# A change to a kernel

A Trainium2 kernel in raw Bass. Each change is traced through the code before it is run; then its result is given, and at the end why.

## The inputs

From the reference program:

~~~python
D_MODEL = 1024
BATCH = 1
SEQ = 512
DEPTH = 1
CHUNK = 64
HEAD_DIM = 64
N_HEADS_SB = 8
N_HEADS_CA = 8
D_SB = N_HEADS_SB * HEAD_DIM
D_CA = N_HEADS_CA * HEAD_DIM
D_MIX = D_SB + D_CA
QUERY_BLOCK = 128
LEFT_CHUNKS = 8
BAND = (LEFT_CHUNKS + 1) * CHUNK
REL_CLIP = 128
N_GROUPS = 4
EXPERTS_PER_GROUP = 8
TOP_K = 2
D_EXPERT = 256
LN_EPS = 1e-5
DEEPNORM_ALPHA = (2.0 * DEPTH) ** 0.25
DEEPNORM_BETA = (8.0 * DEPTH) ** -0.25
kernel_name = "hybrid_stickbreak_chunkrel_hmoe_deepnorm"
_drawn_inputs = setup_inputs
def setup_inputs(seed: int = 0) -> dict:
    key = jax.random.key(seed)
    ks = jax.random.split(key, 16)
    f32 = jnp.float32
    d = D_MODEL
    x = jax.random.normal(ks[0], (BATCH, SEQ, d), f32)
    w_in = jax.random.normal(ks[1], (DEPTH, d, 3 * D_SB + 3 * D_CA), f32) * d ** -0.5
    col_scale = jnp.concatenate([
        jnp.ones((2 * D_SB,), f32), jnp.full((D_SB,), DEEPNORM_BETA, f32),
        jnp.ones((2 * D_CA,), f32), jnp.full((D_CA,), DEEPNORM_BETA, f32)])
    w_in = w_in * col_scale
    w_out = jax.random.normal(ks[2], (DEPTH, D_MIX, d), f32) * D_MIX ** -0.5 * DEEPNORM_BETA
    rel_bias = jax.random.normal(ks[3], (DEPTH, N_HEADS_CA, 2 * REL_CLIP + 1), f32) * 0.1
    ln1_g = 1.0 + 0.01 * jax.random.normal(ks[4], (DEPTH, d), f32)
    ln1_b = 0.01 * jax.random.normal(ks[5], (DEPTH, d), f32)
    w_group = jax.random.normal(ks[6], (DEPTH, d, N_GROUPS), f32) * d ** -0.5
    b_group = 0.01 * jax.random.normal(ks[7], (DEPTH, N_GROUPS), f32)
    w_expert = jax.random.normal(ks[8], (DEPTH, N_GROUPS, d, EXPERTS_PER_GROUP), f32) * d ** -0.5
    b_expert = 0.01 * jax.random.normal(ks[9], (DEPTH, N_GROUPS, EXPERTS_PER_GROUP), f32)
    eshape = (DEPTH, N_GROUPS, EXPERTS_PER_GROUP)
    w_gate = jax.random.normal(ks[10], eshape + (d, D_EXPERT), f32) * d ** -0.5
    w_up = jax.random.normal(ks[11], eshape + (d, D_EXPERT), f32) * d ** -0.5 * DEEPNORM_BETA
    w_down = jax.random.normal(ks[12], eshape + (D_EXPERT, d), f32) * D_EXPERT ** -0.5 * DEEPNORM_BETA
    ln2_g = 1.0 + 0.01 * jax.random.normal(ks[13], (DEPTH, d), f32)
    ln2_b = 0.01 * jax.random.normal(ks[14], (DEPTH, d), f32)
    return {"x": x, "w_in": w_in, "w_out": w_out, "rel_bias": rel_bias,
            "ln1_g": ln1_g, "ln1_b": ln1_b, "w_group": w_group, "b_group": b_group,
            "w_expert": w_expert, "b_expert": b_expert, "w_gate": w_gate, "w_up": w_up,
            "w_down": w_down, "ln2_g": ln2_g, "ln2_b": ln2_b}
def setup_inputs(seed=0):
    import zlib
    import numpy as np
    out = dict(_drawn_inputs(seed))
    spreads = {}
    factors = {'rel_bias': 8.0,
     'ln1_g': 4.53,
     'ln1_b': 4.153,
     'b_group': 8.0,
     'b_expert': 8.0,
     'ln2_g': 5.481,
     'ln2_b': 5.744}
    for name, (base, spread) in spreads.items():
        noise = np.random.default_rng([zlib.crc32(name.encode()), seed]).standard_normal(out[name].shape)
        drawn = base * np.exp(spread * noise) if base else spread * noise
        out[name] = __import__('jax').numpy.asarray(drawn.astype(out[name].dtype))
    for name, factor in factors.items():
        out[name] = (out[name] * factor).astype(out[name].dtype)
    return out
~~~

## The kernel

This version passes the check below. Parts that the changes do not touch are left out, as marked.

~~~python
from contextlib import ExitStack
import concourse.bass as bass
from concourse import mybir
F32 = mybir.dt.float32
F32R = mybir.dt.float32r
BF16 = mybir.dt.bfloat16
I32 = mybir.dt.int32
ALU = mybir.AluOpType
ACT = mybir.ActivationFunctionType
AX = mybir.AxisListType
P = 128
NEG = -1e30
# ... lines 13 to 16 left out
def build(nc, x, w_in, w_out, rel_bias, ln1_g, ln1_b, w_group, b_group, w_expert, b_expert,
          w_gate, w_up, w_down, ln2_g, ln2_b, out):
    DEPTH, D, _ = w_in.shape
    S = x.shape[1]
    T = S // P
    KD = D // P
# ... lines 23 to 26 left out
    HEADS_CA = rel_bias.shape[1]
    REL = rel_bias.shape[2]
    CLIP = REL // 2
    G = w_group.shape[2]
    EG = w_expert.shape[3]
    E = G * EG
    F = w_gate.shape[4]
    FB = F // P
    ALPHA = (2.0 * DEPTH) ** 0.25
    SCALE = DH ** -0.5
    SLOTS = 64
# ... lines 38 to 52 left out
    with ExitStack() as ctx:
        base = (nc.sbuf_base + 63) // 64 * 64
        top = [base]
        def at(name, shape, dt, offset):
            return nc.alloc_sbuf_tensor_at(name, shape, dt, offset=offset)
# ... lines 58 to 61 left out
            return (n + 31) // 32 * 32
        def sb(name, shape, dt=F32):
            t = at(name, shape, dt, top[0])
            top[0] += size(shape, dt)
            return t
        def sem(name):
            return ctx.enter_context(nc.semaphore(name))
        hx = sb("hx", [P, T, D])
        gain_off = top[0]
        gain = sb("gain", [P, D])
# ... lines 72 to 77 stand in the diff
        nmean = sb("nmean", [P, 2 * T])
        row_sq = sb("row_sq", [P, 2 * T])
        std = sb("std", [P, 2 * T])
        rstd = sb("rstd", [P, 2 * T])
# ... lines 82 to 87 stand in the diff
        idx_get = sb("idx_get", [SLOTS, XES], I32)
        idx_put = sb("idx_put", [SLOTS, 2], I32)
        iota_i = sb("iota_i", [P, SLOTS], I32)
        iota_f = sb("iota_f", [P, SLOTS])
        iota_big = sb("iota_big", [P, EG])
        before = sb("before", [P, P], BF16)
        ones = sb("ones", [P, P], BF16)
        ids_i = sb("ids_i", [P, 2, T, 2], I32)
        ids_f = sb("ids_f", [P, 2, T, 2])
        ids_at = sb("ids_at", [P, 2 * T, 2, E])
        logit = sb("logit", [P, T, G + E])
        gmax = sb("gmax", [P, T])
        gdif = sb("gdif", [P, T, G])
        gexp = sb("gexp", [P, T, G])
# ... lines 102 to 106 left out
        gone = sb("gone", [P, T, G])
        picked = sb("picked", [P, T, G, EG])
# ... lines 109 to 120 left out
        ranked = at("ranked", [P, 2, T, E], F32, y_rows_off)
# ... lines 122 to 129 left out
        arena = (top[0] + 63) // 64 * 64
        top[0] = arena
# ... lines 132 to 134 left out
        bias = sb("bias", [P, HEADS_CA, S])
# ... lines 136 to 146 left out
        mask_off = top[0]
        yT_hi = sb("yT_hi", [P, KD, S], F32R)
        yT_lo = sb("yT_lo", [P, KD, S], F32R)
        arena_end = top[0]
        causal_off = top[0]
        causal = sb("causal", [P, S])
        at_rank = at("at_rank", [P, 2 * T, SLOTS], F32, causal_off)
        line = at("line", [HEADS_CA, LINE], F32, mask_off)
        rb = at("rb", [HEADS_CA, REL], F32, mask_off + 4096)
        assert top[0] <= nc.sbuf_usable_end, (top[0], nc.sbuf_usable_end)
        SLOT = (2 * KD * F + FB * D) * 4
        gate_w, up_w, down_w = [], [], []
        for r in range(RING):
            o = arena + r * SLOT
            gate_w.append(at(f"gate_w{r}", [P, KD, F], F32, o))
            up_w.append(at(f"up_w{r}", [P, KD, F], F32, o + KD * F * 4))
            down_w.append(at(f"down_w{r}", [P, FB, D], F32, o + 2 * KD * F * 4))
        last_slot = arena + (RING - 1) * SLOT
        gain2 = at("gain2", [P, D], F32, last_slot)
        shift2 = at("shift2", [P, D], F32, last_slot + D * 4)
        xe_off = arena + RING * SLOT
        xe = at("xe", [SLOTS, XES, D], F32, xe_off)
        top[0] = xe_off + XES * D * 4
        silu_g = sb("silu_g", [P, 2, F])
        hid = sb("hid", [SLOTS, 2, F])
        hidT = sb("hidT", [P, 2, FB, SLOTS])
        assert top[0] <= nc.sbuf_usable_end
        hT = at("hT", [P, KD, S], F32, arena_end - KD * S * 4)
        first_y = at("first_y", [P, T, D], F32, arena)
        second_y = at("second_y", [P, T, D], F32, arena + T * D * 4)
        bank = ctx.enter_context(nc.psum_tensor("bank", [P, 8, 512], F32))
        SC = bank[:, 0:2, :]
        TR = [bank[:, 2, :], bank[:, 3, :]]
        PQ, PK = bank[:, 4, :], bank[:, 5, :]
        PV = bank[:, 6, :]
        YT = bank[:, 7, :]
        XE = bank[:, 6, :].rearrange("p (c s) -> p c s", c=KD)
        GATE = [bank[0:SLOTS, 4 + i, 0:F] for i in range(2)]
        UP = [bank[SLOTS:2 * SLOTS, 4 + i, 0:F] for i in range(2)]
        HT = [bank[:, 2 + i, 0:FB * SLOTS].rearrange("p (b s) -> p b s", b=FB) for i in range(2)]
        DN = [[bank[j * SLOTS:(j + 1) * SLOTS, i, :] for j in range(2)] for i in range(2)]
# ... lines 188 to 201 left out
        s_abs = sem("s_abs"); s_exp = sem("s_exp"); s_ln = sem("s_ln"); s_relu = sem("s_relu")
        s_scan = sem("s_scan"); s_wlog = sem("s_wlog")
        s_p = sem("s_p")
        s_mx = sem("s_mx"); s_nmx = sem("s_nmx"); s_inv = sem("s_inv")
        s_tr = [sem("s_tr0"), sem("s_tr1")]
        s_wT = [sem("s_wT0"), sem("s_wT1")]
        s_pv = [sem("s_pv0"), sem("s_pv1")]
        s_y = sem("s_y"); s_yt = sem("s_yt"); s_yTh = sem("s_yTh"); s_yTl = sem("s_yTl")
        s_mix = sem("s_mix")
# ... lines 211 to 216 stand in the diff
        s_onehot = sem("s_onehot"); s_rank = sem("s_rank"); s_passes = sem("s_passes")
        s_slots = sem("s_slots"); s_empty = sem("s_empty"); s_lower = sem("s_lower"); s_slotted = sem("s_slotted"); s_idx = sem("s_idx")
        s_xe0 = sem("s_xe0")
        s_gate_w = [sem(f"s_gate_w{r}") for r in range(RING)]
        s_up_w = [sem(f"s_up_w{r}") for r in range(RING)]
        s_down_w = [sem(f"s_down_w{r}") for r in range(RING)]
        s_gidx = sem("s_gidx"); s_pidx = sem("s_pidx")
        s_get = [sem(f"s_get{a}") for a in range(XES)]
        s_xeT = sem("s_xeT"); s_xeTs = sem("s_xeTs")
# ... lines 226 to 230 left out
        s_scaled = sem("s_scaled")
# ... lines 232 to 252 left out
        def _(sp):
            for t in range(T):
                sp.dma_start(hx[:, t, :], x_v[:, t, :]).then_inc(s_x[t], 16)
# ... lines 256 to 259 left out
            for n in range(CHUNKS_V):
# ... lines 261 to 266 left out
                if n == 4:
                    sp.wait_ge(s_line, 2)
                    sp.dma_start(line_dram, line[:, :].unsqueeze(1).broadcast_to([HEADS_CA, P, LINE])).then_inc(s_line_out, 16)
                if n == 6:
                    sp.wait_ge(s_line_out, 16)
                    sp.dma_start(bias[:, :, :], bass.AP(line_dram.tensor, P - 1, [[LINE - 1, P], [P * LINE, HEADS_CA], [1, S]])
                                 ).then_inc(s_bias, 16)
            for first_col, first_pair, pairs in ((0, 0, PAIRS_SB), (3 * D_SB, PAIRS_SB, PAIRS - PAIRS_SB)):
                with sp.Fori(0, pairs) as i:
                    for j in range(2):
                        chunk_free(FIRST_QK + 2 * first_pair + j + 2 * i)
                        sp.nop(nofuse=True)
                        src = w_in_v[:, :, ds(first_col + (1 - j) * D_SB + P * i, P)]
                        sp.dma_start(raw[:, j, :].rearrange("p (c m) -> p c m", c=KD), src).then_inc(s_raw[j], 16)
# ... lines 281 to 286 stand in the diff
                        sp.dma_start(w_route[:, :, 0:G], w_group[0].rearrange("(p c) g -> p c g", p=P)
                                     ).then_inc(s_rw, 16)
                        for g in range(G):
                            sp.dma_start(w_route[:, :, G + g * EG:G + (g + 1) * EG],
                                         w_expert[0, g].rearrange("(p c) e -> p c e", p=P)).then_inc(s_rw, 16)
            def expert_matrix(r, e, which):
                one = slice(e, e + 1) if isinstance(e, int) else ds(e, 1)
                if which == 0:
                    sp.dma_start(gate_w[r][:, :, :].rearrange("p c f -> p (c f)"),
# ... lines 296 to 319 left out
            for t in range(T):
                sp.wait_ge(s_h, t + 1)
                sp.dma_start(h_v[:, t, :], hx[:, t, :]).then_inc(s_hst, 16)
# ... lines 323 to 343 left out
            sp.dma_start(gain2[:, :], everywhere(ln2_g[0], D)).then_inc(s_vec2, 16)
            sp.dma_start(shift2[:, :], everywhere(ln2_b[0], D)).then_inc(s_vec2, 16)
            sp.wait_ge(s_passes, 1)
            n_passes = sp.value_load(passes_i[0:1, 0:1], min_val=0, max_val=S // SLOTS)
# ... lines 348 to 359 left out
            for t in range(T):
                if t < T - 1:
                    sp.wait_ge(s_h, T + t + 1)
                else:
                    sp.wait_ge(s_last, 1)
                sp.dma_start(out_v[:, t, :], hx[:, t, :]).then_inc(s_out, 16)
            sp.wait_ge(s_out, 16 * T)
        @block.gpsimd
        def _(pool):
            pool.memset(ident[:, :], 0.0).then_inc(s_ident, 1)
            pool.wait_ge(s_ident, 1)
            pool.affine_select(out=ident[:, :], in_=ident[:, :], compare_op=ALU.not_equal, fill=1.0, base=0,
                               pattern=[[-1, P]], channel_multiplier=1).then_inc(s_ident, 1)
            pool.memset(causal[:, :], 0.0).then_inc(s_mask, 1)
            pool.wait_ge(s_mask, 1)
# ... lines 375 to 380 stand in the diff
            pool.memset(eps[:, :], LN_EPS).then_inc(s_const, 1)
            pool.wait_ge(s_const, 5)
            pool.affine_select(out=before[:, :], in_=ones[:, :], compare_op=ALU.is_gt, fill=0.0, base=0,
                               pattern=[[1, P]], channel_multiplier=-1).then_inc(s_const, 1)
            def low_part(n, slot):
                pool.wait_ge(s_hi, n + 1)
                nc.gpsimd.tensor_tensor(w_lo[:, slot, :], raw[:, slot, :], w_hi[:, slot, :].bitcast(F32),
                                        ALU.subtract).then_inc(s_lo, 1)
            for n in range(FIRST_QK + 4):
# ... lines 390 to 395 left out
                pool.nop(nofuse=True)
                nc.gpsimd.tensor_scalar(R[:, :, 0:W[b]], Z[:, b % 2, :, 0:W[b]], 0.0, None,
                                        ALU.max).then_inc(s_relu, 1)
            with pool.Fori(0, PAIRS_SB) as i:
                relu(i, 0)
                relu(i, 1)
                low_part(FIRST_QK + 4 + 2 * i, 0)
                relu(i, 2)
                relu(i, 3)
# ... lines 405 to 417 stand in the diff
            pool.wait_ge(s_idx, 1)
            pool.wait_ge(s_xe0, 1)
            def get(a, n, e):
                nc.gpsimd.tensor_copy(idx_get[:, a:a + 1], idx_all[:, 0, ds(e, 1)]).then_inc(s_gidx, 1)
                pool.wait_ge(s_gidx, n + 1)
                pool.nop(nofuse=True)
                pool.indirect_dma_start(
                    out=xe[:, a, :], out_offset=None, in_=h_dram,
                    in_offset=bass.IndirectOffsetOnAxis(ap=idx_get[:, a:a + 1], axis=0), bounds_check=S - 1,
                    oob_is_err=False).then_inc(s_get[a], 16)
            def put(q, n, e):
# ... lines 429 to 433 left out
                pool.indirect_dma_start(
                    out=y_dram, out_offset=bass.IndirectOffsetOnAxis(ap=idx_put[:, q:q + 1], axis=0),
                    in_=y_rows[0:SLOTS, q, :], in_offset=None, bounds_check=2 * S - 1,
# ... lines 437 to 461 left out
            n_passes = pool.value_load(passes_i[0:1, 0:1], min_val=0, max_val=S // SLOTS)
# ... lines 463 to 465 left out
                    pool.nop(nofuse=True)
                    with pool.Fori(0, E) as e:
                        n = E * ps + e
                        get(0, n, e)
                        put(0, n, e)
                        pool.wait_ge(s_put[0], 16 * n + (16 - 8 * E))
                        pool.nop(nofuse=True)
            with pool.Else():
                pool.nop(nofuse=True)
# ... lines 475 to 481 stand in the diff
            act.sem_inc(s_wlog, CREDIT_WLOG)
            act.sem_inc(s_scan, CREDIT_SCAN)
            for h in range(2):
                act.sem_inc(s_tr[h], CREDIT_TR)
                act.sem_inc(s_wT[h], CREDIT_WT)
                act.sem_inc(s_pv[h], CREDIT_PV)
            act.sem_inc(s_y, 1)
            act.sem_inc(s_z, CREDIT_Z)
            act.sem_inc(s_yt, 1)
            act.sem_inc(s_yTl, 1)
            def high_part(n, slot, use, used=None):
# ... lines 493 to 496 left out
                nc.scalar.activation(w_hi[:, slot, :], raw[:, slot, :], ACT.Copy).then_inc(s_hi, 1)
            def turned_x(c):
                act.wait_ge(s_xT, c + 1)
                nc.scalar.activation(xT_hi[:, c, :], bank[:, c, :], ACT.Copy).then_inc(s_xTh, 1)
# ... lines 501 to 511 left out
            for b in (4, 0, 2, 6):
                nc.scalar.activation(values[:, b % 4, (b // 4) * D_SB:(b // 4 + 1) * D_SB], bank[:, b, :],
                                     ACT.Copy).then_inc(s_vout_a, 1)
                if b == 4:
                    high_part(FIRST_QK + 1, 1, FIRST_QK // 2, (s_vused, CHUNKS_V))
            def k_high(i):
# ... lines 518 to 520 left out
                for h in range(2):
                    for half in range(2):
                        ins = nc.scalar.activation(k_hi[half * DH:(half + 1) * DH, h, :],
                                                   PK[h * DH:(h + 1) * DH, :], ACT.Copy)
                    ins.then_inc(s_khi, 1)
            def q_high(i):
                act.wait_ge(s_pq, i + 1)
                for h in range(2):
                    own = slice(h * DH, (h + 1) * DH)
                    ins = nc.scalar.activation(q_both[own, h, :], PQ[own, :], ACT.Copy, scale=SCALE)
# ... lines 531 to 535 left out
            def weights_out(i, o, h=0):
# ... lines 537 to 539 left out
                nc.scalar.activation(wT[:, h, 0:W[b]], TR[h][:, 0:W[b]], ACT.Copy).then_inc(s_wT[h], 1)
            def softplus(i, o):
# ... lines 542 to 547 left out
                nc.scalar.activation(l, l, ACT.Exp, scale=-1.0).then_inc(s_exp, 1)
                act.wait_ge(s_exp, u + 1)
                nc.scalar.activation(l, l, ACT.Ln, bias=1.0).then_inc(s_ln, 1)
# ... lines 551 to 555 left out
            def soft_weights(i, o):
                b, u = ORDER[o], unit(i, o)
                act.wait_ge(s_nmx, u - UNITS * PAIRS_SB + 1)
                for h in range(2):
                    z = Z[:, b % 2, h, 0:W[b]]
                    ins = nc.scalar.activation(z, z, ACT.Exp, bias=nnear[:, b % 2, h:h + 1],
# ... lines 562 to 594 left out
                pair(i, STICK, STICK)
            pair(PAIRS_SB, SOFT, STICK)
            with act.Fori(PAIRS_SB + 1, PAIRS - 1) as i:
                pair(i, SOFT, SOFT)
            pair(PAIRS - 1, SOFT, SOFT)
            weights_out(PAIRS - 1, 2)
            soft_weights(PAIRS - 1, 3)
            weights_out(PAIRS - 1, 3)
            for n in range(FIRST_OUT + 2, CHUNKS):
                high_part(n, n % 2, n // 2, (s_oused, n - 1 - FIRST_OUT))
# ... lines 605 to 616 stand in the diff
                nc.scalar.activation(std[:, n:n + 1], row_sq[:, n:n + 1], ACT.Sqrt, bias=eps[:, 0:1], scale=1.0 / D
                                     ).then_inc(s_sqrt, 1)
            def centre_and_root(first):
                for n in range(first, first + T):
                    centre(n)
                    root(n)
            centre_and_root(0)
            for t in range(T):
                act.wait_ge(s_hT, t + 1)
                nc.scalar.activation(hT[:, 0:KD // 2, t * P:(t + 1) * P],
                                     bank[:, 2 * t, :].rearrange("p (c s) -> p c s", c=KD // 2), ACT.Copy
                                     ).then_inc(s_hTe_act, 1)
            act.wait_ge(s_route, 3)
# ... lines 630 to 639 stand in the diff
                    act.wait_ge(s_prod, n - 1)
                nc.scalar.activation(silu_g[SLOTS:2 * SLOTS, q, :], GATE[q], ACT.Silu).then_inc(s_silu, 1)
            def first_half_out(q, n, put_uses):
                act.wait_ge(s_dn, n + 1)
                if not isinstance(n, int) or n >= 2:
                    act.wait_ge(s_put[q], 16 * put_uses)
                nc.scalar.activation(y_rows[0:SLOTS, q, 0:D // 2], DN[q][0], ACT.Copy).then_inc(s_ya, 1)
            def step(n, q, put_uses, more=True):
# ... lines 648 to 654 stand in the diff
            with act.Fori(1, EXPERT_ROUNDS) as rd:
                for r in range(RING):
                    step(rd * RING + r, r % 2, rd * (RING // 2) + r // 2)
            for n in range(RING * EXPERT_ROUNDS, E):
                step(n, n % 2, n // 2, more=n + 1 < E)
            act.wait_ge(s_passes, 1)
            n_passes = act.value_load(passes_i[0:1, 0:1], min_val=0, max_val=S // SLOTS)
            with act.If(n_passes > 1):
                with act.Fori(1, n_passes) as ps:
                    with act.Fori(0, E) as e:
# ... lines 665 to 671 left out
        def _(dve):
# ... lines 673 to 677 left out
            for c in range(KD):
                dve.wait_ge(s_xTh, c + 1)
                nc.vector.tensor_tensor(xT_lo[:, c, :], bank[:, c, :], xT_hi[:, c, :].bitcast(F32),
                                        ALU.subtract).then_inc(s_xTl, 1)
            dve.wait_ge(s_bias, 16)
            nc.vector.memset(bias[0:P // 2, :, S - P // 2:], NEG).then_inc(s_bmask, 1)
# ... lines 684 to 686 left out
            nc.vector.tensor_scalar(iota_big[:, :], iota_f[:, 0:EG], BIG, None, ALU.add).then_inc(s_bmask, 1)
# ... lines 688 to 690 left out
            for b in (5, 1, 3, 7):
                nc.vector.tensor_copy(values[:, b % 4, (b // 4) * D_SB:(b // 4 + 1) * D_SB], bank[:, b, :]
                                      ).then_inc(s_vout_d, 1)
            def q_out(i):
                dve.wait_ge(s_qhi, i + 1)
                for h in range(2):
                    own, other = slice(h * DH, (h + 1) * DH), slice((1 - h) * DH, (2 - h) * DH)
                    ins = nc.vector.scalar_tensor_tensor(out=q_both[other, h, :], in0=PQ[own, :], scalar=SCALE,
                                                         in1=q_both[own, h, :].bitcast(F32), op0=ALU.mult,
# ... lines 700 to 718 left out
            def masked(i, o):
# ... lines 720 to 722 left out
                nc.vector.tensor_tensor(Z[:, b % 2, :, 0:W[b]], SC[:, :, 0:W[b]],
                                        causal[:, S - W[b]:].unsqueeze(1).broadcast_to([P, 2, W[b]]),
                                        ALU.add).then_inc(s_z, 1)
            def later_sum(i, o):
# ... lines 727 to 729 left out
                for h in range(2):
                    l, r = L[:, b % 2, h, 0:W[b]][:, ::-1], R[:, h, 0:W[b]][:, ::-1]
                    ins = nc.vector.tensor_tensor_scan(l, l, r, 0.0, ALU.add, ALU.add)
# ... lines 733 to 736 left out
            def y_out(i, kind):
# ... lines 738 to 742 left out
                else:
                    dve.wait_ge(s_inv, unit(i + 1, 0) - first_u)
                    nc.vector.tensor_tensor(y_pair[:, :, :].rearrange("p t (h d) -> p t h d", h=2),
                                            PV.rearrange("p (t h d) -> p t h d", t=T, h=2),
                                            pinv[:, :, :].unsqueeze(3).broadcast_to([P, T, 2, DH]),
                                            ALU.mult).then_inc(s_y, 1)
            def pair_out(i):
                dve.wait_ge(s_yt, i + 2)
                nc.vector.tensor_scalar(yT_hi[:, ds(i, 1), :].rearrange("p c s -> p (c s)"), YT, 1.0, None,
                                        ALU.mult).then_inc(s_yTh, 1)
# ... lines 753 to 759 left out
            def biased(i, o):
# ... lines 761 to 763 left out
                heads = bias[:, ds(2 * i - 2 * PAIRS_SB, 2), S - W[b]:]
                nc.vector.tensor_tensor(Z[:, b % 2, :, 0:W[b]], SC[:, :, 0:W[b]], heads, ALU.add).then_inc(s_z, 1)
            def maximum(i, o):
                b, u = ORDER[o], unit(i, o)
                dve.wait_ge(s_z, u + 1 + CREDIT_Z)
                nc.vector.tensor_reduce(near[:, b % 2, :], Z[:, b % 2, :, 0:W[b]], AX.X, ALU.max).then_inc(s_mx, 1)
                dve.wait_ge(s_mx, u - first_u + 1)
                nc.vector.tensor_scalar(nnear[:, b % 2, :], near[:, b % 2, :], -1.0, None, ALU.mult
                                        ).then_inc(s_nmx, 1)
            def inverse(i, o):
# ... lines 774 to 777 left out
                nc.vector.reciprocal(pinv[:, b, :], psumd[:, b % 2, :]).then_inc(s_inv, 1)
# ... lines 779 to 823 left out
            with dve.Fori(PAIRS_SB + 1, PAIRS - 1) as i:
                pair(i, SOFT, SOFT)
            pair(PAIRS - 1, SOFT, SOFT)
            weights_out(PAIRS - 1, 2)
            inverse(PAIRS - 1, 3)
            weights_out(PAIRS - 1, 3)
            y_out(PAIRS - 1, SOFT)
            pair_out(PAIRS - 1)
            def mean(n):
# ... lines 833 to 846 stand in the diff
                                               in1=bank[:, 2 * t:2 * t + 2, :].rearrange("p b n -> p (b n)"),
                                               op0=ALU.mult, op1=ALU.add, accum_out=row_sum[:, t:t + 1]
# ... lines 849 to 863 stand in the diff
            def then(ins):
                steps[0] += 1
                ins.then_inc(s_route, 1)
                dve.wait_ge(s_route, steps[0])
            def across(a, n):
                return a.unsqueeze(2).broadcast_to([P, T, n])
            def iota(n):
                return iota_f[:, 0:n].unsqueeze(1).broadcast_to([P, T, n])
            def first_max(values_, best, index, n):
                then(nc.vector.tensor_tensor(same[:, :, 0:n], values_, across(best, n), ALU.is_equal))
                then(nc.vector.scalar_tensor_tensor(
# ... lines 875 to 882 stand in the diff
            glog = logit[:, :, 0:G]
            then(nc.vector.tensor_reduce(gmax[:, :], glog, AX.X, ALU.max))
            then(nc.vector.tensor_tensor(gdif[:, :, :], glog, across(gmax[:, :], G), ALU.subtract))
            first_max(glog, gmax[:, :], gidx[:, :], G)
            then(nc.vector.tensor_tensor(gone[:, :, :], iota(G), across(gidx[:, :], G), ALU.is_equal))
            then(nc.vector.tensor_tensor(picked[:, :, :, :],
                                         logit[:, :, G:].rearrange("p t (g e) -> p t g e", g=G),
                                         gone[:, :, :].unsqueeze(3).broadcast_to([P, T, G, EG]), ALU.mult))
            then(nc.vector.tensor_reduce(elog[:, :, :], picked[:, :, :, :].rearrange("p t g e -> p t e g"),
                                         AX.X, ALU.add))
            then(nc.vector.tensor_reduce(emax[:, 0, :], elog[:, :, :], AX.X, ALU.max))
            first_max(elog[:, :, :], emax[:, 0, :], eidx[:, 0, :], EG)
            then(nc.vector.tensor_tensor(eone[:, :, :], iota(EG), across(eidx[:, 0, :], EG), ALU.is_equal))
            then(nc.vector.scalar_tensor_tensor(out=elog[:, :, :], in0=eone[:, :, :], scalar=NEG, in1=elog[:, :, :],
                                                op0=ALU.mult, op1=ALU.add))
            then(nc.vector.tensor_reduce(emax[:, 1, :], elog[:, :, :], AX.X, ALU.max))
            first_max(elog[:, :, :], emax[:, 1, :], eidx[:, 1, :], EG)
            nc.vector.tensor_tensor(edif[:, :], emax[:, 1, :], emax[:, 0, :], ALU.subtract).then_inc(s_eexp, 1)
            then(nc.vector.scalar_tensor_tensor(
                out=expert[:, :, :], in0=gidx[:, :].unsqueeze(1).broadcast_to([P, 2, T]), scalar=float(EG),
                in1=eidx[:, :, :], op0=ALU.mult, op1=ALU.add))
# ... lines 904 to 906 left out
            nc.vector.tensor_tensor(chosen_b[:, :, :], chosen[:, 0, :, :], chosen[:, 1, :, :], ALU.add
                                    ).then_inc(s_onehot, 1)
            then(nc.vector.tensor_tensor(
                ids_at[:, :, :, :],
                chosen[:, :, :, :].rearrange("p k t e -> p (k t) e").unsqueeze(2).broadcast_to([P, 2 * T, 2, E]),
                ids_f[:, :, :, :].rearrange("p k t c -> p (k t) c").unsqueeze(3).broadcast_to([P, 2 * T, 2, E]),
                ALU.mult))
            dve.wait_ge(s_rank, 1)
            RK = bank[:, 1, 0:T * E].rearrange("p (t e) -> p t e", t=T)
            for k in range(2):
                ins = nc.vector.tensor_tensor(ranked[:, k, :, :], chosen[:, k, :, :], RK, ALU.mult)
            then(ins)
            then(nc.vector.tensor_reduce(rank[:, :, :], ranked[:, :, :, :], AX.X, ALU.add))
            def fill_slots(ps):
                nc.vector.tensor_tensor(
                    at_rank[:, :, :], iota_f[:, :].unsqueeze(1).broadcast_to([P, 2 * T, SLOTS]),
                    rank[:, :, :].rearrange("p k t -> p (k t)").unsqueeze(2).broadcast_to([P, 2 * T, SLOTS]),
                    ALU.is_equal).then_inc(s_slots, 1)
                dve.wait_ge(s_slotted, ps + 1)
                found = bank[0:SLOTS, 7, 0:2 * E].rearrange("p (c e) -> p c e", c=2)
                nc.vector.tensor_scalar(empty[:, :, :], found, 0.0, float(FAR), ALU.is_equal, ALU.mult
                                        ).then_inc(s_empty, 1)
                dve.wait_ge(s_empty, ps + 1)
                nc.vector.scalar_tensor_tensor(out=idx_all[:, :, :], in0=found, scalar=-1.0, in1=empty[:, :, :],
                                               op0=ALU.add, op1=ALU.add).then_inc(s_idx, 1)
            fill_slots(0)
            then(nc.vector.tensor_reduce(count_f[:, :], bank[:, 2, 0:E], AX.X, ALU.max))
            then(nc.vector.tensor_scalar(count_i[:, :], count_f[:, :], float(SLOTS - 1), None, ALU.add))
            nc.vector.tensor_single_scalar(passes_i[:, :], count_i[:, :], SLOTS.bit_length() - 1,
                                           ALU.logical_shift_right).then_inc(s_passes, 1)
            dve.wait_ge(s_gexp, 1)
            then(nc.vector.tensor_reduce(gsum[:, :], gexp[:, :, :], AX.X, ALU.add))
            then(nc.vector.reciprocal(gprob[:, :], gsum[:, :]))
            dve.wait_ge(s_eexp, 2)
            then(nc.vector.tensor_scalar(esum[:, :], eexp[:, :], 1.0, None, ALU.add))
            then(nc.vector.reciprocal(einv[:, :], esum[:, :]))
            then(nc.vector.tensor_tensor(gate[:, 0, :], einv[:, :], gprob[:, :], ALU.mult))
            then(nc.vector.tensor_tensor(gate[:, 1, :], eexp[:, :], gate[:, 0, :], ALU.mult))
# ... lines 945 to 951 stand in the diff
            def product(q, n):
                dve.wait_ge(s_silu, n + 1)
                if not isinstance(n, int) or n >= 2:
                    dve.wait_ge(s_hidT, n - 1)
                nc.vector.tensor_tensor(hid[:, q, :], silu_g[SLOTS:2 * SLOTS, q, :], UP[q], ALU.mult
                                        ).then_inc(s_prod, 1)
            def turned_out(q, n):
                dve.wait_ge(s_hidT, n + 1)
                if not isinstance(n, int) or n >= 2:
                    dve.wait_ge(s_dn, n - 1)
                nc.vector.tensor_copy(hidT[:, q, :, :], HT[q]).then_inc(s_hid, 1)
            def second_half_out(q, n, put_uses):
# ... lines 964 to 966 left out
                nc.vector.tensor_copy(y_rows[0:SLOTS, q, D // 2:], DN[q][1]).then_inc(s_yd, 1)
            def expert_step(n, q, put_uses, left=2):
                if left >= 2:
                    step(q, n + 2)
                if left >= 1:
                    product(1 - q, n + 1)
                second_half_out(q, n, put_uses)
                if left >= 1:
                    turned_out(1 - q, n + 1)
            step(0, 0)
# ... lines 977 to 984 stand in the diff
            for n in range(RING * EXPERT_ROUNDS, E):
                expert_step(n, n % 2, n // 2, left=E - 1 - n)
            n_passes = dve.value_load(passes_i[0:1, 0:1], min_val=0, max_val=S // SLOTS)
            with dve.If(n_passes > 1):
                with dve.Fori(1, n_passes) as ps:
                    dve.wait_ge(s_put[0], 16 * E * ps + (-8 * E))
                    dve.wait_ge(s_put[1], 16 * (E // 2))
                    nc.vector.tensor_scalar(rank[:, :, :], rank[:, :, :], float(-SLOTS), None, ALU.add
                                            ).then_inc(s_lower, 1)
                    dve.wait_ge(s_lower, ps)
                    fill_slots(ps)
                    with dve.Fori(0, E) as e:
                        n = E * ps + e
                        step(0, n)
                        product(0, n)
                        turned_out(0, n)
                        second_half_out(0, n, n + (-E // 2))
            with dve.Else():
# ... lines 1003 to 1008 stand in the diff
                                               in1=hx[:, t, :], op0=ALU.mult, op1=ALU.add).then_inc(s_res1, 1)
            add_first(0)
            for t in range(T):
                n = T + t
                dve.wait_ge(s_res1, t + 1)
                nc.vector.scalar_tensor_tensor(out=hx[:, t, :], in0=second_y[:, t, :], scalar=gate[:, 1, t:t + 1],
                                               in1=hx[:, t, :], op0=ALU.mult, op1=ALU.add,
                                               accum_out=row_sum[:, n:n + 1]).then_inc(s_res, 1)
                mean(n)
# ... lines 1018 to 1026 stand in the diff
            pe.wait_ge(s_ident, 2)
            for c in range(KD):
                for t in range(T):
                    if c == 0:
                        pe.wait_ge(s_x[t], 16)
                    mm = nc.tensor.transpose(bank[:, c, t * P:(t + 1) * P], hx[:, t, c * P:(c + 1) * P], ident[:, :])
                mm.then_inc(s_xT, 1)
            def split_products(dst, a_hi, a_lo, b_hi, b_lo, start, stop):
                nc.tensor.matmul(dst, a_hi, b_hi, start=start, stop=False)
                nc.tensor.matmul(dst, a_lo, b_hi, start=False, stop=False)
                return nc.tensor.matmul(dst, a_hi, b_lo, start=False, stop=stop)
            for c in range(KD):
                pe.wait_ge(s_lo, c + 1)
                for g in range(2):
                    for t in range(T):
# ... lines 1042 to 1045 left out
                        mm = split_products(bank[:, 4 * g + t, :], xT_hi[:, c, a], xT_lo[:, c, a],
# ... lines 1047 to 1112 left out
            def out_products(t, c):
                for j in range(2):
                    a = slice(t * P, (t + 1) * P)
                    n = slice(j * 512, (j + 1) * 512)
                    mm = split_products(bank[:, 2 * t + j, :], yT_hi[:, c, a], yT_lo[:, c, a],
# ... lines 1118 to 1181 left out
                    mm.then_inc(s_oused, 1)
            def turn_h(t):
                pe.wait_ge(s_h, t + 1)
                for c in range(KD):
                    mm = nc.tensor.transpose(bank[:, 2 * t + c // 4, c % 4 * P:(c % 4 + 1) * P], hx[:, t, c::KD],
                                             ident[:, :])
                mm.then_inc(s_hT, 1)
            def route(t):
                pe.wait_ge(s_hTe_act, t + 1)
# ... lines 1191 to 1201 stand in the diff
            pe.wait_ge(s_const, 6)
            for t in range(T):
                for j in range(t + 1):
                    nc.tensor.matmul(bank[:, 1, t * E:(t + 1) * E], before[:, :] if j == t else ones[:, :],
                                     chosen_b[:, j, :], start=(j == 0), stop=(j == t))
            for t in range(T):
                mm = nc.tensor.matmul(bank[:, 2, 0:E], ones[:, :], chosen_b[:, t, :], start=(t == 0),
                                      stop=(t == T - 1))
            mm.then_inc(s_rank, 1)
            def slots(ps):
                pe.wait_ge(s_slots, ps + 1)
                for j in range(2 * T):
                    mm = nc.tensor.matmul(bank[0:SLOTS, 7, 0:2 * E], at_rank[:, j, :],
# ... lines 1215 to 1218 left out
            def turn_x(a, n, use):
                pe.wait_ge(s_get[a], 16 * use + 16)
                if not isinstance(n, int) or n > 0:
                    pe.wait_ge(s_xeTs, n)
                    pe.nop(nofuse=True)
                for c in range(KD):
                    mm = nc.tensor.transpose(XE[:, c, :], xe[:, a, c::KD], ident[0:SLOTS, 0:SLOTS])
                mm.then_inc(s_xeT, 1)
            def gate_up(q, n, r, use):
                pe.wait_ge(s_gate_w[r], 16 * use + 16)
                pe.wait_ge(s_up_w[r], 16 * use + 16)
                pe.wait_ge(s_xeTs, n + 1)
                if not isinstance(n, int) or n >= 2:
                    pe.wait_ge(s_prod, n - 1)
                for c in range(KD):
                    nc.tensor.matmul(GATE[q], xeT[:, q, c, :], gate_w[r][:, c, :], start=(c == 0), stop=(c == KD - 1))
                    mm = nc.tensor.matmul(UP[q], xeT[:, q, c, :], up_w[r][:, c, :], start=(c == 0),
                                          stop=(c == KD - 1))
                mm.then_inc(s_gu, 1)
            def turn_hidden(q, n):
# ... lines 1239 to 1242 left out
                for b in range(FB):
                    mm = nc.tensor.transpose(HT[q][:, b, :], hid[:, q, b * P:(b + 1) * P], ident[0:SLOTS, 0:SLOTS])
# ... lines 1245 to 1276 left out
            n_passes = pe.value_load(passes_i[0:1, 0:1], min_val=0, max_val=S // SLOTS)
# ... lines 1278 to 1288 left out
_INS = ["x", "w_in", "w_out", "rel_bias", "ln1_g", "ln1_b", "w_group", "b_group", "w_expert", "b_expert",
# ... lines 1290 to 1303 left out
~~~

## The check

Each version is built for the chip and then run in the instruction-level simulator with its race detector on. The run must end, and the outputs must be finite and agree with the reference within bounds. A version can fail by a data race, a semaphore race, a deadlock, NaN or inf, wrong values, a read of memory that it has not written, or a refusal by the build. The simulator fills memory that was never written with NaN and refuses most reads of bytes that still belong to an earlier tile.

## Change 1, to the kernel above

~~~diff
--- before.py
+++ after.py
@@ -72,6 +72,10 @@
         shift = sb("shift", [P, D])
         w_route = sb("w_route", [P, KD, G + E])
         b_route = sb("b_route", [P, G + E])
+        w_gained = sb("w_gained", [P, KD, G + E])
+        shift_dot = sb("shift_dot", [P, G + E])
+        gain_T = sb("gain_T", [P, KD])
+        shift_T = sb("shift_T", [P, KD])
         ident = sb("ident", [P, P])
         eps = sb("eps", [P, 1])
         row_sum = sb("row_sum", [P, 2 * T])
@@ -82,6 +86,8 @@
         y_rows_off = top[0]
         y_rows = sb("y_rows", [P, 2, D])
         squares = at("squares", [P, 2, D], F32, y_rows_off)
+        shifted_w = at("shifted_w", [P, KD, G + E], F32, top[0])
+        ones_f = at("ones_f", [P, P], F32, top[0] + 2048)
         xeT = sb("xeT", [P, 2, KD, SLOTS])
         idx_all = sb("idx_all", [SLOTS, 2, E], I32)
         empty = sb("empty", [SLOTS, 2, E])
@@ -211,6 +217,7 @@
         s_vec = sem("s_vec"); s_vec2 = sem("s_vec2")
         s_res = sem("s_res"); s_mean = sem("s_mean"); s_centred = sem("s_centred"); s_sq = sem("s_sq")
         s_sqrt = sem("s_sqrt"); s_rstd = sem("s_rstd"); s_gain = sem("s_gain"); s_h = sem("s_h")
+        s_gained = sem("s_gained"); s_dot = sem("s_dot"); s_broute = sem("s_broute"); s_xg = sem("s_xg"); s_norm2 = sem("s_norm2"); s_alpha = sem("s_alpha")
         s_hst = sem("s_hst"); s_hT = sem("s_hT"); s_hTe_act = sem("s_hTe_act"); s_hTe_dve = sem("s_hTe_dve"); s_logit = sem("s_logit")
         s_rw = sem("s_rw"); s_last = sem("s_last")
         s_route = sem("s_route"); s_gexp = sem("s_gexp"); s_eexp = sem("s_eexp")
@@ -281,6 +288,8 @@
                 if first_pair == 0:
                     sp.dma_start(gain[:, :], everywhere(ln1_g[0], D)).then_inc(s_vec, 16)
                     sp.dma_start(shift[:, :], everywhere(ln1_b[0], D)).then_inc(s_vec, 16)
+                    sp.dma_start(gain_T[:, :], ln1_g[0].rearrange("(p c) -> p c", p=P)).then_inc(s_rw, 16)
+                    sp.dma_start(shift_T[:, :], ln1_b[0].rearrange("(p c) -> p c", p=P)).then_inc(s_rw, 16)
                     sp.dma_start(b_route[:, 0:G], everywhere(b_group[0], G)).then_inc(s_rw, 16)
                     sp.dma_start(b_route[:, G:], everywhere(b_expert[0], E)).then_inc(s_rw, 16)
                     with nc.allow_non_contiguous_dma(reason="router weights, once, short rows"):
@@ -375,6 +384,7 @@
             pool.affine_select(out=causal[:, (T - 1) * P:], in_=causal[:, (T - 1) * P:], compare_op=ALU.is_gt,
                                fill=NEG, base=0, pattern=[[-1, P]], channel_multiplier=1).then_inc(s_mask, 1)
             pool.memset(ones[:, :], 1.0).then_inc(s_const, 1)
+            pool.memset(ones_f[:, :], 1.0).then_inc(s_dot, 1)
             pool.iota(iota_i[:, :], pattern=[[1, SLOTS]], base=0, channel_multiplier=0).then_inc(s_const, 1)
             pool.iota(ids_i[:, :, :, 0], pattern=[[0, 2], [P, T]], base=1, channel_multiplier=1).then_inc(s_const, 1)
             pool.iota(ids_i[:, :, :, 1], pattern=[[S, 2], [P, T]], base=1, channel_multiplier=1).then_inc(s_const, 1)
@@ -405,13 +415,6 @@
                 low_part(FIRST_QK + 5 + 2 * i, 1)
             for n in range(FIRST_QK + 4 + 2 * PAIRS_SB, CHUNKS):
                 low_part(n, n % 2)
-            def shifted(n, vector=shift):
-                t = n % T
-                pool.wait_ge(s_gain, n + 1)
-                nc.gpsimd.tensor_tensor(hx[:, t, :], hx[:, t, :], vector[:, :], ALU.add).then_inc(s_h, 1)
-            pool.wait_ge(s_vec, 32)
-            for n in range(T):
-                shifted(n)
             pool.wait_ge(s_logit, T)
             pool.memset(xe[:, :, :], 0.0).then_inc(s_xe0, 1)
             pool.wait_ge(s_hst, 16 * T)
@@ -475,7 +478,9 @@
             pool.sem_inc(s_all, 1)
             pool.wait_ge(s_vec2, 32)
             for n in range(T, 2 * T - 1):
-                shifted(n, shift2)
+                t = n % T
+                pool.wait_ge(s_gain, t + 1)
+                nc.gpsimd.tensor_tensor(hx[:, t, :], hx[:, t, :], shift2[:, :], ALU.add).then_inc(s_h, 1)
         @block.scalar
         def _(act):
             nc.scalar.preload_act_table_set("natural_log_exp_and_others")
@@ -605,12 +610,9 @@
             def centre(n):
                 t = n % T
                 act.wait_ge(s_mean, n + 1)
-                nc.scalar.activation(hx[:, t, :], hx[:, t, :], ACT.Identity, bias=nmean[:, n:n + 1]
-                                     ).then_inc(s_centred, 1)
-                act.wait_ge(s_centred, n + 1)
                 if n % T >= 2:
                     act.wait_ge(s_sq, n - 1)
-                nc.scalar.activation(squares[:, t % 2, :], hx[:, t, :], ACT.Square,
+                nc.scalar.activation(squares[:, t % 2, :], hx[:, t, :], ACT.Square, bias=nmean[:, n:n + 1],
                                      accum_out=row_sq[:, n:n + 1]).then_inc(s_sq, 1)
             def root(n):
                 act.wait_ge(s_sq, n + 1)
@@ -630,10 +632,6 @@
             nc.scalar.activation(gexp[:, :, :], gdif[:, :, :], ACT.Exp).then_inc(s_gexp, 1)
             act.wait_ge(s_eexp, 1)
             nc.scalar.activation(eexp[:, :], edif[:, :], ACT.Exp).then_inc(s_eexp, 1)
-            act.wait_ge(s_hst, 16 * T)
-            act.wait_ge(s_hT, T)
-            for t in range(T):
-                nc.scalar.activation(hx[:, t, :], hx[:, t, :], ACT.Copy, scale=ALPHA).then_inc(s_scaled, 1)
             def silu(q, n):
                 act.wait_ge(s_gu, n + 1)
                 if not isinstance(n, int) or n >= 2:
@@ -648,7 +646,6 @@
                 if more:
                     silu(1 - q, n + 1)
                 first_half_out(q, n, put_uses)
-            act.wait_ge(s_scaled, T)
             silu(0, 0)
             for n in range(RING):
                 step(n, n % 2, n // 2)
@@ -833,14 +830,24 @@
                 dve.wait_ge(s_res, n + 1)
                 nc.vector.tensor_scalar(nmean[:, n:n + 1], row_sum[:, n:n + 1], -1.0 / D, None, ALU.mult
                                         ).then_inc(s_mean, 1)
-            def scaled(n, vector=gain):
-                t = n % T
+            def reciprocal(n):
                 dve.wait_ge(s_sqrt, n + 1)
                 nc.vector.reciprocal(rstd[:, n:n + 1], std[:, n:n + 1]).then_inc(s_rstd, 1)
                 dve.wait_ge(s_rstd, n + 1)
-                nc.vector.scalar_tensor_tensor(out=hx[:, t, :], in0=hx[:, t, :], scalar=rstd[:, n:n + 1],
-                                               in1=vector[:, :], op0=ALU.mult, op1=ALU.mult).then_inc(s_gain, 1)
-            dve.wait_ge(s_vec, 32)
+            def normalised(t):
+                reciprocal(t)
+                nc.vector.tensor_scalar(hx[:, t, :], hx[:, t, :], nmean[:, t:t + 1], rstd[:, t:t + 1],
+                                        ALU.add, ALU.mult).then_inc(s_h, 1)
+            dve.wait_ge(s_rw, 16 * (5 + G))
+            nc.vector.tensor_tensor(w_gained[:, :, :], w_route[:, :, :],
+                                    gain_T[:, :].unsqueeze(2).broadcast_to([P, KD, G + E]), ALU.mult
+                                    ).then_inc(s_gained, 1)
+            nc.vector.tensor_tensor(shifted_w[:, :, :], w_route[:, :, :],
+                                    shift_T[:, :].unsqueeze(2).broadcast_to([P, KD, G + E]), ALU.mult
+                                    ).then_inc(s_gained, 1)
+            dve.wait_ge(s_gained, 2)
+            nc.vector.tensor_reduce(shift_dot[:, :], shifted_w[:, :, :].rearrange("p c n -> p n c"), AX.X, ALU.add
+                                    ).then_inc(s_gained, 1)
             for t in range(T):
                 dve.wait_ge(s_mix, t + 1)
                 nc.vector.scalar_tensor_tensor(out=hx[:, t, :], in0=hx[:, t, :], scalar=ALPHA,
@@ -849,15 +856,15 @@
                                                ).then_inc(s_res, 1)
                 mean(t)
                 if t >= 2:
-                    scaled(t - 2)
+                    normalised(t - 2)
             def half_hT(t):
                 dve.wait_ge(s_hT, t + 1)
                 nc.vector.tensor_copy(hT[:, KD // 2:, t * P:(t + 1) * P],
                                       bank[:, 2 * t + 1, :].rearrange("p (c s) -> p c s", c=KD // 2)
                                       ).then_inc(s_hTe_dve, 1)
-            scaled(T - 2)
+            normalised(T - 2)
             half_hT(0)
-            scaled(T - 1)
+            normalised(T - 1)
             for t in range(1, T):
                 half_hT(t)
             steps = [0]
@@ -875,8 +882,11 @@
                     out=cand[:, :, 0:n], in0=same[:, :, 0:n], scalar=-BIG,
                     in1=iota_big[:, 0:n].unsqueeze(1).broadcast_to([P, T, n]), op0=ALU.mult, op1=ALU.add))
                 then(nc.vector.tensor_reduce(index, cand[:, :, 0:n], AX.X, ALU.min))
+            dve.wait_ge(s_dot, 2)
+            nc.vector.tensor_tensor(b_route[:, :], b_route[:, :], bank[:, 0, T * (G + E):(T + 1) * (G + E)], ALU.add
+                                    ).then_inc(s_broute, 1)
+            dve.wait_ge(s_broute, 1)
             dve.wait_ge(s_logit, T)
-            dve.wait_ge(s_rw, 16 * (3 + G))
             LG = bank[:, 0, 0:T * (G + E)].rearrange("p (t n) -> p t n", t=T)
             then(nc.vector.tensor_tensor(logit[:, :, :], LG, b_route[:, :].unsqueeze(1).broadcast_to([P, T, G + E]),
                                          ALU.add))
@@ -945,7 +955,12 @@
             def step(q, n):
                 dve.wait_ge(s_xeT, n + 1)
                 wait_gu(n)
-                nc.vector.tensor_copy(xeT[:, q, :, :], XE).then_inc(s_xeTs, 1)
+                nc.vector.tensor_tensor(xeT[:, q, :, :], XE, gain_T[:, :].unsqueeze(2).broadcast_to([P, KD, SLOTS]),
+                                        ALU.mult).then_inc(s_xg, 1)
+                dve.wait_ge(s_xg, n + 1)
+                nc.vector.tensor_tensor(xeT[:, q, :, :], xeT[:, q, :, :],
+                                        shift_T[:, :].unsqueeze(2).broadcast_to([P, KD, SLOTS]), ALU.add
+                                        ).then_inc(s_xeTs, 1)
             def wait_gu(n):
                 if not isinstance(n, int) or n >= 2:
                     dve.wait_ge(s_gu, n - 1)
@@ -977,8 +992,19 @@
             step(1, 1)
             product(0, 0)
             turned_out(0, 0)
+            dve.wait_ge(s_vec, 32)
+            dve.wait_ge(s_hst, 16 * T)
+            dve.wait_ge(s_hT, T)
+            def scaled_rows(t):
+                nc.vector.scalar_tensor_tensor(out=hx[:, t, :], in0=hx[:, t, :], scalar=ALPHA, in1=gain[:, :],
+                                               op0=ALU.mult, op1=ALU.mult).then_inc(s_alpha, 1)
+                dve.wait_ge(s_alpha, t + 1)
+                nc.vector.scalar_tensor_tensor(out=hx[:, t, :], in0=shift[:, :], scalar=ALPHA, in1=hx[:, t, :],
+                                               op0=ALU.mult, op1=ALU.add).then_inc(s_scaled, 1)
             for n in range(RING):
                 expert_step(n, n % 2, n // 2)
+                if 1 <= n <= T:
+                    scaled_rows(n - 1)
             with dve.Fori(1, EXPERT_ROUNDS) as rd:
                 for r in range(RING):
                     expert_step(rd * RING + r, r % 2, rd * (RING // 2) + r // 2)
@@ -1003,6 +1029,13 @@
                 dve.nop(nofuse=True)
             dve.wait_ge(s_scaled, T)
             dve.wait_ge(s_vec2, 32)
+            def gained(n):
+                t = n % T
+                reciprocal(n)
+                nc.vector.tensor_scalar(hx[:, t, :], hx[:, t, :], nmean[:, n:n + 1], rstd[:, n:n + 1],
+                                        ALU.add, ALU.mult).then_inc(s_norm2, 1)
+                dve.wait_ge(s_norm2, t + 1)
+                nc.vector.tensor_tensor(hx[:, t, :], hx[:, t, :], gain2[:, :], ALU.mult).then_inc(s_gain, 1)
             def add_first(t):
                 dve.wait_ge(s_first[t], 32)
                 nc.vector.scalar_tensor_tensor(out=hx[:, t, :], in0=first_y[:, t, :], scalar=gate[:, 0, t:t + 1],
@@ -1018,9 +1051,9 @@
                 if t + 1 < T:
                     add_first(t + 1)
                 if t >= 1:
-                    scaled(n - 1, gain2)
-            scaled(2 * T - 1, gain2)
-            dve.wait_ge(s_gain, 2 * T)
+                    gained(n - 1)
+            gained(2 * T - 1)
+            dve.wait_ge(s_gain, T)
             nc.vector.tensor_tensor(hx[:, T - 1, :], hx[:, T - 1, :], shift2[:, :], ALU.add).then_inc(s_last, 1)
         @block.tensor
         def _(pe):
@@ -1191,11 +1224,15 @@
                 pe.wait_ge(s_hTe_dve, t + 1)
                 for c in range(KD):
                     mm = nc.tensor.matmul(bank[:, 0, t * (G + E):(t + 1) * (G + E)], hT[:, c, t * P:(t + 1) * P],
-                                          w_route[:, c, :], start=(c == 0), stop=(c == KD - 1))
+                                          w_gained[:, c, :], start=(c == 0), stop=(c == KD - 1))
                 mm.then_inc(s_logit, 1)
-            pe.wait_ge(s_rw, 16 * (3 + G))
+            pe.wait_ge(s_gained, 3)
+            pe.wait_ge(s_dot, 1)
             for t in range(T):
                 turn_h(t)
+            pe.wait_ge(s_hTe_act, 1)
+            nc.tensor.matmul(bank[:, 0, T * (G + E):(T + 1) * (G + E)], ones_f[:, :], shift_dot[:, :], start=True,
+                             stop=True).then_inc(s_dot, 1)
             for t in range(T):
                 route(t)
             pe.wait_ge(s_onehot, 1)
~~~

### Trace

1. The hunks in order.
- Allocation: new `w_gained` [128,8,36], `shift_dot` [128,36], `gain_T` and `shift_T` [128,8].
- Overlays: `shifted_w` and `ones_f` sit at the offset then given to `xeT`.
- Semaphores: `s_gained`, `s_dot`, `s_broute`, `s_xg`, `s_norm2`, `s_alpha`.
- SP: two more loads on `s_rw`.
- Pool: memset of `ones_f` (`s_dot`); first-norm `shifted` removed with its waits on `s_vec` and `s_gain`; second-norm waits become `t + 1`.
- ACT: no in-place centring, bias moves into Square; the ALPHA copies and their waits are removed.
- DVE: `reciprocal`, `normalised`, router weight products, addition of PSUM bank 0 columns into `b_route`, two-op `step`, `scaled_rows`, `gained`.
- PE: `w_gained` in `route`, and a ones matmul into bank 0 columns 144:180.

2. Overlays. `xeT` holds 2*8*64*4 = 4096 bytes. `shifted_w` takes bytes 0..1151 and `ones_f` takes 2048..2559, so both lie inside it and are disjoint. Can `step(0, 0)` overwrite them too early? `shifted_w` is last read by the `tensor_reduce` that brings `s_gained` to 3. `ones_f` is last read by the PE matmul that brings `s_dot` to 2. DVE passes `dve.wait_ge(s_dot, 2)` before any `step`, and PE waits for `s_gained` 3 before that matmul. Both are ordered. Growth is 1152 + 160 + 32 + 32 = 1376 bytes; the total cannot be formed because `RING` and several allocations are left out.

3. Router loads. `s_rw` receives `gain_T`, `shift_T`, two biases, `w_group` and G expert loads: 2 + 2 + 1 + 4 = 9. DVE waits for 16 * (5 + G) = 144, the full total, so every load has landed. The layout `(p c)` puts feature 8p + c at partition p, matching `hx[:, t, c::KD]` in the transposes.

4. Algebra. Logits were (xhat*g + b)·w + bias. They become xhat·(g*w) plus the sum of b*w plus bias. `shift_dot[p]` sums over c, and a ones matmul sums over p, giving all 128 partitions the value. The matmul has K=128, M=128, N=36 in fp32, all from SBUF, with output bytes 576..719 of bank 0, which fits.

5. First norm. Square with `bias=nmean[:, n:n + 1]` waits for `s_mean` n+1, and the `squares` buffer for n=2 waits for `s_sq` 1. `normalised(t)` writes `hx` only after `s_sqrt` t+1, which follows `s_sq` t+1, so ACT has finished reading the row. `(x + nmean) * rstd` takes two fp32 pointer scalars, which is legal. `s_h` goes 1..4 from DVE; the PE waits t+1 and the SP store waits t+1 agree.

6. Bank 0 before the dot matmul. `turn_h(0)` fills banks 0 and 1. ACT reads bank 0 and increments `s_hTe_act`. `pe.wait_ge(s_hTe_act, 1)` precedes the new matmul, so it does not overwrite unread columns. Its `start=True` clears bits in bank 0 only; each `route(t)` then starts its own columns 36t..36t+35 and completes before the next, and columns 144:180 keep their data. The value survives.

7. Bank 0 after the dot matmul. What holds PE out of bank 0 while DVE reads it? PE continues at once with
`for t in range(T): route(t)`
which writes `bank[:, 0, t*36:(t+1)*36]`, eight fp32 matmuls each. DVE runs
`dve.wait_ge(s_dot, 2)`
`nc.vector.tensor_tensor(b_route..., bank[:, 0, T * (G + E):(T + 1) * (G + E)], ALU.add)`
and only afterwards `dve.wait_ge(s_logit, T)`.
Run by hand: DVE issues `half_hT(1)`, (2), (3). The completion of `half_hT(3)` makes `s_hTe_dve` 4. PE's `route(3)` waits for exactly that, and DVE's next work is the `b_route` addition. With `s_dot` already 2, `route(3)` writes columns 108:144 of bank 0 on partitions 0..127 while DVE reads columns 144:180 on the same partitions. If PE lags, routes 0..2 overlap as well.

8. Does disjointness of columns save it? The Trainium skill, in "PSUM — Partial Sum Buffer", says that two engines using one bank and quadrant at the same time collide even at disjoint columns, that the hardware does not arbitrate, and that colliding reads mostly return wrong data. Here all four quadrants coincide. No semaphore orders the read against `route`: `s_dot` 2 precedes the routes, nothing in `route` waits for `s_broute`, and the `s_logit` wait stands after the read. The old code read bank 0 only after `s_logit` reached T. This suspicion stays open and is a fault.

9. Expert input. `step` writes `xeT` from `XE`, waits for `s_xg` n+1, adds the shift and increments `s_xeTs`. PE needs `s_xeTs` n+1 before reading, and the earlier slot readers are covered by `wait_gu(n)`, `s_gu` n-1. For n=0, 1, 2 the counts are 1, 2, 3; in later passes n = E*ps + e continues them. Each operation has at most one PSUM input.

10. `scaled_rows`. It waits for `s_vec` 32, `s_hst` 64 and `s_hT` 4, the waits removed from ACT and Pool. `if 1 <= n <= T` inside `range(RING)` needs RING of at least 5 to reach `s_scaled` 4. With RING 4 only three rows would be scaled and `dve.wait_ge(s_scaled, T)` would hang. RING's value is left out, so nothing is concluded. `gain` now lives into the expert phase; whether a left-out line reuses `gain_off` in between is also unseen. Either would be met later than step 7.

11. Second norm. `s_gain` now receives T increments only. Pool waits for t+1 = 1..3 and DVE for 4 before `s_last`. `s_norm2` t+1 separates the two DVE operations. Pool raises `s_h` from 4 to 7, matching SP's T + t + 1. These counts balance.

12. Weighing. The bank 0 conflict in step 7 is unordered on every schedule and is released by the very increment that frees both parties. It comes before the expert phase, where the unseen RING and `gain_off` matters lie. The forecast is that the race detector reports a PSUM bank conflict between the `route` matmuls and the `b_route` addition.

Verdict before the run: it fails with a data race (chance of passing: 9 in 100).

### Result

The version failed with a data race.

~~~text
PsumBankConflict: PSUM bank conflict (core 0): DVE READ(bank) and the earlier PE WRITE(bank) both use PSUM bank 0, partitions 0-31, and nothing orders them: the earlier instruction is PE instruction #1323 and engine DVE is only synchronized with PE instructions through #1313.
Prior Instruction I-4235 :  PE Matmult out=[dt.float32@bank_set+36:[[4096, 128], [1, 36]]] in=[dt.float32@w_gained_54_set+36:[[288, 128], [1, 36]], dt.float32@hT_159_set+640:[[4096, 128], [1, 128]]] start_tensor_calc=False stop_tensor_calc=False tile_size=(128, 128) tile_position=(0, 0) 
Current Instruction I-2370 : DVE TensorTensor wait:S[s_dot]>=2 out=[dt.float32@b_route_53_set:[[36, 128], [1, 36]]] in=[dt.float32@b_route_53_set:[[36, 128], [1, 36]], dt.float32@bank_set+144:[[4096, 128], [1, 36]]] op=AluOpType.add  update:S[s_broute]++1
~~~

## Trying a fix

Step 7 found this fault. PE instruction #1323 is `route(1)` at `c` = 1: output `bank`+36, `w_gained`+36, `hT`+640. The DVE instruction is the `b_route` addition from `bank`+144, which waits only for `s_dot`. Its read must follow all routes, so the `s_logit` wait belongs before it.

~~~diff
--- before.py
+++ after.py
@@ -884,8 +884,8 @@
                 then(nc.vector.tensor_reduce(index, cand[:, :, 0:n], AX.X, ALU.min))
             dve.wait_ge(s_dot, 2)
+            dve.wait_ge(s_logit, T)
             nc.vector.tensor_tensor(b_route[:, :], b_route[:, :], bank[:, 0, T * (G + E):(T + 1) * (G + E)], ALU.add
                                     ).then_inc(s_broute, 1)
             dve.wait_ge(s_broute, 1)
-            dve.wait_ge(s_logit, T)
             LG = bank[:, 0, 0:T * (G + E)].rearrange("p (t n) -> p t n", t=T)
             then(nc.vector.tensor_tensor(logit[:, :, :], LG, b_route[:, :].unsqueeze(1).broadcast_to([P, T, G + E]),
~~~

The fourth `s_logit` increment follows every `route` matmul, and PE then waits for `s_onehot`, which DVE raises only after the addition. Bank 0 is therefore quiet during the read, and columns 144:180 keep their data. No `route` waits for `s_broute`, so no deadlock arises and no count or space changes. The risks left are the unseen `RING` and any unseen reuse of `gain_off`, which the first fault could have hidden; a pass is more likely. Chance of passing: 78 in 100.

The patched version passed the check.

The pass confirms that the addition no longer meets a PE write in bank 0; the patched version was not run on a chip. The patch cures the fault and keeps the whole change, giving up only a start of the addition before the routes end. "Its read must follow all routes" is too strong: routes that waited for `s_broute` would also order it. The pass also clears both risks on left-out lines for this check.

## Why change 1 failed

The rule that decides the case is in the Trainium skill's page "PSUM — Partial Sum Buffer": accesses by two engines need order per bank and quadrant, whatever the columns. Before the change, `dve.wait_ge(s_logit, T)` stood before the routing read of bank 0. A chip can be harmed: the same page says that such overlap raises an error and mostly corrupts colliding reads, here the read that feeds the bias of the logits (not run).

The trace in hindsight. The forecast before the first run was right. Steps 7 and 8 decided it. Step 7 stressed `route(3)`; the message caught `route(1)`, which it covered with "If PE lags". Step 12's "released by the very increment that frees both parties" is false: DVE waits for `s_dot` 2, and `s_hTe_dve` 4 frees only `route(3)`. Step 8's "read bank 0 only after `s_logit`" holds for the logits; the residual addition at t=0 also reads bank 0, under `s_mix`. Step 9's cover by `wait_gu(n)` holds while the slots alternate; in the later passes every `step(0, n)` writes slot 0, and `s_gu` n-1 does not count the reads of n-1. There the `s_silu` wait in `product(0, n - 1)`, which follows `s_gu` n, covers them. Steps 2 and 10 left the space total, `RING` and `gain_off` open on left-out lines; the patched version keeps that code, so its pass settles them for this check.

To carry over. When a small result is parked in spare columns of a PSUM bank, check that its read is ordered against every access by another engine to the same bank and quadrant of partitions, whatever the columns.
